# RMS-norm feature sums: split into high and low float32r parts and summed over partitions with two float32r matmuls

A Trainium2 kernel in raw Bass, reviewed for correctness before it was run.

## The reference

~~~python
import jax, jax.numpy as jnp
from jax import lax
import numpy as np
D_MODEL = 1024
BATCH = 1
SEQ = 1024
DEPTH = 2
HEAD_DIM = 64
POOL_WIDTH = D_MODEL // 4
POOL_WINDOWS = (2, 4, 8, 16)
N_POOL_GROUPS = len(POOL_WINDOWS)
POOL_GC = POOL_WIDTH // N_POOL_GROUPS
ATTN_WIDTH = D_MODEL - POOL_WIDTH
N_ATTN_HEADS = ATTN_WIDTH // HEAD_DIM
DIL_PATTERNS = ((128, 1), (512, 4), (2048, 16))
HEADS_PER_PATTERN = N_ATTN_HEADS // len(DIL_PATTERNS)
ROT_DIM = HEAD_DIM // 4
ROPE_THETA = 500000.0
BLK = 128
D_FF = 4 * D_MODEL
PLE_DIM = 256
EPS = 1e-6
def rmsnorm(x, g):
    xf = x.astype(jnp.float32)
    y = xf * lax.rsqrt(jnp.mean(xf * xf, axis=-1, keepdims=True) + EPS)
    return (y * g.astype(jnp.float32)).astype(x.dtype)
def rotary_tables(positions, dtype):
    inv_freq = ROPE_THETA ** (-jnp.arange(0, ROT_DIM, 2, dtype=jnp.float32) / ROT_DIM)
    ang = positions.astype(jnp.float32)[..., None] * inv_freq
    return jnp.cos(ang)[:, :, None, :].astype(dtype), jnp.sin(ang)[:, :, None, :].astype(dtype)
def apply_partial_rotary(x, cos, sin):
    half = ROT_DIM // 2
    x1 = x[..., :half]
    x2 = x[..., half:ROT_DIM]
    rot = jnp.concatenate([x1 * cos - x2 * sin, x2 * cos + x1 * sin], axis=-1)
    return jnp.concatenate([rot, x[..., ROT_DIM:]], axis=-1)
def pool_mixer(u, w, scale):
    B, S, _ = u.shape
    ug = u.reshape(B, S, N_POOL_GROUPS, POOL_GC).astype(jnp.float32)
    c = lax.cumsum(ug, axis=1)
    c0 = jnp.pad(c, ((0, 0), (1, 0), (0, 0), (0, 0)))
    t = jnp.arange(S, dtype=jnp.int32)
    win = jnp.array(POOL_WINDOWS, dtype=jnp.int32)
    lo = jnp.maximum(t[:, None] + 1 - win[None, :], 0)
    c_lo = jnp.take_along_axis(c0, lo[None, :, :, None], axis=1)
    cnt = (t[:, None] + 1 - lo).astype(jnp.float32)
    y = ((c - c_lo) / cnt[None, :, :, None] - ug).astype(u.dtype)
    y = jnp.einsum('bsgc,gcd->bsgd', y, w).reshape(B, S, POOL_WIDTH)
    return y * scale
def dilated_window_attention(q, k, v, window, dil):
    B, S, H, Dh = q.shape
    steps = window // dil
    L = -(-S // (dil * BLK)) * BLK
    pad = L * dil - S
    nb = L // BLK
    def to_strided(a):
        a = jnp.pad(a, ((0, 0), (0, pad), (0, 0), (0, 0)))
        a = a.reshape(B, L, dil, H, Dh).transpose(0, 2, 1, 3, 4)
        return a.reshape(B, dil, nb, BLK, H, Dh)
    def with_prev(a):
        prev = jnp.pad(a[:, :, :-1], ((0, 0), (0, 0), (1, 0), (0, 0), (0, 0), (0, 0)))
        return jnp.concatenate([prev, a], axis=3)
    qs = to_strided(q)
    kb = with_prev(to_strided(k))
    vb = with_prev(to_strided(v))
    s = jnp.einsum('brnqhd,brnkhd->brnhqk', qs, kb,
                   preferred_element_type=jnp.float32) * (HEAD_DIM ** -0.5)
    qi = jnp.arange(nb)[:, None] * BLK + jnp.arange(BLK)[None, :]
    ki = jnp.arange(nb)[:, None] * BLK - BLK + jnp.arange(2 * BLK)[None, :]
    dist = qi[:, :, None] - ki[:, None, :]
    valid = (dist >= 0) & (dist <= steps) & (ki[:, None, :] >= 0)
    s = jnp.where(valid[None, None, :, None], s, -jnp.inf)
    m = jnp.max(s, axis=-1, keepdims=True)
    e = jnp.exp(s - m)
    l = jnp.sum(e, axis=-1, keepdims=True)
    o = jnp.einsum('brnhqk,brnkhd->brnqhd', e / l, vb.astype(jnp.float32))
    lse = (m + jnp.log(l))[..., 0]
    o = o.reshape(B, dil, L, H, Dh).transpose(0, 2, 1, 3, 4).reshape(B, L * dil, H, Dh)[:, :S]
    lse = lse.transpose(0, 1, 2, 4, 3).reshape(B, dil, L, H).transpose(0, 2, 1, 3)
    lse = lse.reshape(B, L * dil, H)[:, :S]
    return o, lse
def dilated_mixer(q, k, v):
    outs, lses = [], []
    for g, (window, dil) in enumerate(DIL_PATTERNS):
        sl = slice(g * HEADS_PER_PATTERN, (g + 1) * HEADS_PER_PATTERN)
        o, lse = dilated_window_attention(q[:, :, sl], k[:, :, sl], v[:, :, sl], window, dil)
        outs.append(o)
        lses.append(lse)
    wts = jax.nn.softmax(jnp.stack(lses, axis=0), axis=0)
    o = jnp.concatenate([outs[g] * wts[g][..., None] for g in range(len(DIL_PATTERNS))], axis=2)
    B, S = q.shape[0], q.shape[1]
    return o.reshape(B, S, ATTN_WIDTH).astype(q.dtype)
def first_inputs(seed: int = 0) -> dict:
    key = jax.random.key(seed)
    ks = jax.random.split(key, 16)
    f32 = jnp.float32
    n_in = POOL_WIDTH + 3 * ATTN_WIDTH
    return {
        "x": jax.random.normal(ks[0], (BATCH, SEQ, D_MODEL), f32),
        "p": jax.random.normal(ks[1], (DEPTH, BATCH, SEQ, PLE_DIM), f32),
        "positions": jnp.broadcast_to(jnp.arange(SEQ, dtype=jnp.int32), (BATCH, SEQ)),
        "norm1": 1.0 + 0.02 * jax.random.normal(ks[2], (DEPTH, D_MODEL), f32),
        "w_in": jax.random.normal(ks[3], (DEPTH, D_MODEL, n_in), f32) * D_MODEL ** -0.5,
        "pool_w": jax.random.normal(ks[4], (DEPTH, N_POOL_GROUPS, POOL_GC, POOL_GC), f32) * POOL_GC ** -0.5,
        "pool_scale": 1.0 + 0.02 * jax.random.normal(ks[5], (DEPTH, POOL_WIDTH), f32),
        "w_out": jax.random.normal(ks[6], (DEPTH, POOL_WIDTH + ATTN_WIDTH, D_MODEL), f32) * (POOL_WIDTH + ATTN_WIDTH) ** -0.5,
        "norm2": 1.0 + 0.02 * jax.random.normal(ks[7], (DEPTH, D_MODEL), f32),
        "w_up": jax.random.normal(ks[8], (DEPTH, D_MODEL, D_FF), f32) * D_MODEL ** -0.5,
        "w_down": jax.random.normal(ks[9], (DEPTH, D_FF, D_MODEL), f32) * D_FF ** -0.5,
        "norm3": 1.0 + 0.02 * jax.random.normal(ks[10], (DEPTH, D_MODEL), f32),
        "w_gate": jax.random.normal(ks[11], (DEPTH, D_MODEL, D_MODEL), f32) * D_MODEL ** -0.5,
        "w_ple": jax.random.normal(ks[12], (DEPTH, PLE_DIM, D_MODEL), f32) * PLE_DIM ** -0.5,
        "final_norm": 1.0 + 0.02 * jax.random.normal(ks[13], (D_MODEL,), f32),
    }
def first_block(x, p, positions, norm1, w_in, pool_w, pool_scale, w_out, norm2, w_up, w_down,
              norm3, w_gate, w_ple, final_norm):
    B, S, _ = x.shape
    cos, sin = rotary_tables(positions, x.dtype)
    h = x
    for i in range(DEPTH):
        hn = rmsnorm(h, norm1[i])
        z = hn @ w_in[i]
        u = z[..., :POOL_WIDTH]
        q, k, v = jnp.split(z[..., POOL_WIDTH:], 3, axis=-1)
        q = apply_partial_rotary(q.reshape(B, S, N_ATTN_HEADS, HEAD_DIM), cos, sin)
        k = apply_partial_rotary(k.reshape(B, S, N_ATTN_HEADS, HEAD_DIM), cos, sin)
        v = v.reshape(B, S, N_ATTN_HEADS, HEAD_DIM)
        pool_out = pool_mixer(u, pool_w[i], pool_scale[i])
        attn_out = dilated_mixer(q, k, v)
        h = h + jnp.concatenate([pool_out, attn_out], axis=-1) @ w_out[i]
        hn = rmsnorm(h, norm2[i])
        h = h + jnp.square(jax.nn.relu(hn @ w_up[i])) @ w_down[i]
        gate = jax.nn.sigmoid(rmsnorm(h, norm3[i]) @ w_gate[i])
        h = h + gate * (p[i] @ w_ple[i])
    return rmsnorm(h, final_norm)
DEPTH_2 = 1
ATT_HEAD_DIM = 64
D_ATT = D_MODEL // 2
N_ATT_HEADS = D_ATT // ATT_HEAD_DIM
D_CONV = D_MODEL // 2
N_CONV_GROUPS = 8
CONV_WIDTH = 31
Q_BLOCK = 128
LN_EPS = 1e-5
GATE_INIT_STD = 0.02
DEEPNORM_ALPHA = (2 * DEPTH_2) ** 0.25
DEEPNORM_BETA = (8 * DEPTH_2) ** -0.25
IN_WIDTHS = (D_ATT, D_ATT, D_ATT, D_ATT, D_CONV, D_CONV, D_CONV, D_MODEL, D_MODEL)
D_IN = sum(IN_WIDTHS)
def _split_points():
    pts, acc = [], 0
    for w in IN_WIDTHS[:-1]:
        acc += w
        pts.append(acc)
    return pts
def layer_norm(x, g, b):
    xf = x.astype(jnp.float32)
    mu = jnp.mean(xf, axis=-1, keepdims=True)
    var = jnp.mean(jnp.square(xf - mu), axis=-1, keepdims=True)
    return ((xf - mu) * lax.rsqrt(var + LN_EPS) * g + b).astype(x.dtype)
def stick_breaking_attention(q, k, v):
    S = q.shape[1]
    scale = ATT_HEAD_DIM ** -0.5
    outs = []
    for blk in range(S // Q_BLOCK):
        q0 = blk * Q_BLOCK
        q1 = q0 + Q_BLOCK
        qb = q[:, q0:q1]
        kb = k[:, :q1]
        vb = v[:, :q1]
        z = jnp.einsum('bthd,bshd->bhts', qb, kb).astype(jnp.float32) * scale
        t_pos = q0 + jnp.arange(Q_BLOCK)[:, None]
        s_pos = jnp.arange(q1)[None, :]
        causal = s_pos < t_pos
        log_fail = jnp.where(causal, jax.nn.log_sigmoid(-z), 0.0)
        later = lax.cumsum(log_fail, axis=3, reverse=True) - log_fail
        w = jnp.where(causal, jnp.exp(jax.nn.log_sigmoid(z) + later), 0.0)
        outs.append(jnp.einsum('bhts,bshd->bthd', w.astype(vb.dtype), vb))
    return jnp.concatenate(outs, axis=1)
def causal_depthwise_conv(u, w, b):
    C = u.shape[-1]
    up = jnp.pad(u, ((0, 0), (CONV_WIDTH - 1, 0), (0, 0)))
    out = lax.conv_general_dilated(up, w[:, None, :].astype(u.dtype), window_strides=(1,), padding='VALID',
                                   dimension_numbers=('NWC', 'WIO', 'NWC'), feature_group_count=C)
    return out + b
def hybrid_layer(x, w_in, b_in, conv_w, conv_b, conv_ln_g, conv_ln_b,
                 w_att_proj, w_conv_proj, b_conv_proj, w_out, ln_g, ln_b):
    B, S, _ = x.shape
    u = jnp.einsum('bsd,de->bse', x, w_in) + b_in
    q, k, v, z_att, glu_a, glu_b, z_conv, g_att, g_conv = jnp.split(u, _split_points(), axis=-1)
    heads = lambda t: t.reshape(B, S, N_ATT_HEADS, ATT_HEAD_DIM)
    att = stick_breaking_attention(heads(q), heads(k), heads(v)).reshape(B, S, D_ATT)
    att_branch = jnp.einsum('bsc,cd->bsd', att * jax.nn.silu(z_att), w_att_proj)
    c = glu_a * jax.nn.sigmoid(glu_b)
    c = causal_depthwise_conv(c, conv_w, conv_b)
    c = jax.nn.silu(layer_norm(c, conv_ln_g, conv_ln_b))
    conv_branch = jnp.einsum('bsc,cd->bsd', c * jax.nn.silu(z_conv), w_conv_proj) + b_conv_proj
    merged = jax.nn.sigmoid(g_att) * att_branch + jax.nn.sigmoid(g_conv) * conv_branch
    y = jnp.einsum('bsd,de->bse', merged, w_out)
    return layer_norm(DEEPNORM_ALPHA * x + y, ln_g, ln_b)
def second_inputs(seed: int = 0) -> dict:
    key = jax.random.key(seed)
    ks = jax.random.split(key, 13)
    L, D = DEPTH_2, D_MODEL
    nrm = lambda k, shape, s: jax.random.normal(k, shape, jnp.float32) * s
    x = nrm(ks[0], (BATCH, SEQ, D), 1.0)
    col_scale = jnp.ones((D_IN,), jnp.float32).at[2 * D_ATT:3 * D_ATT].set(DEEPNORM_BETA)
    w_in = nrm(ks[1], (L, D, D_IN), D ** -0.5) * col_scale
    b_in = nrm(ks[2], (L, D_IN), GATE_INIT_STD)
    conv_w = nrm(ks[3], (L, CONV_WIDTH, D_CONV), CONV_WIDTH ** -0.5)
    conv_b = nrm(ks[4], (L, D_CONV), GATE_INIT_STD)
    conv_ln_g = 1.0 + nrm(ks[5], (L, D_CONV), GATE_INIT_STD)
    conv_ln_b = nrm(ks[6], (L, D_CONV), GATE_INIT_STD)
    w_att_proj = nrm(ks[7], (L, D_ATT, D), D_ATT ** -0.5 * DEEPNORM_BETA)
    w_conv_proj = nrm(ks[8], (L, D_CONV, D), D_CONV ** -0.5 * DEEPNORM_BETA)
    b_conv_proj = nrm(ks[9], (L, D), GATE_INIT_STD)
    w_out = nrm(ks[10], (L, D, D), D ** -0.5 * DEEPNORM_BETA)
    ln_g = 1.0 + nrm(ks[11], (L, D), GATE_INIT_STD)
    ln_b = nrm(ks[12], (L, D), GATE_INIT_STD)
    return {'x': x, 'w_in': w_in, 'b_in': b_in, 'conv_w': conv_w, 'conv_b': conv_b,
            'conv_ln_g': conv_ln_g, 'conv_ln_b': conv_ln_b, 'w_att_proj': w_att_proj,
            'w_conv_proj': w_conv_proj, 'b_conv_proj': b_conv_proj, 'w_out': w_out,
            'ln_g': ln_g, 'ln_b': ln_b}
def second_block(x, w_in, b_in, conv_w, conv_b, conv_ln_g, conv_ln_b,
              w_att_proj, w_conv_proj, b_conv_proj, w_out, ln_g, ln_b):
    for l in range(DEPTH_2):
        x = hybrid_layer(x, w_in[l], b_in[l], conv_w[l], conv_b[l], conv_ln_g[l], conv_ln_b[l],
                         w_att_proj[l], w_conv_proj[l], b_conv_proj[l], w_out[l], ln_g[l], ln_b[l])
    return x
_first_inputs = second_inputs
def second_inputs(seed=0):
    import zlib
    import numpy as np
    out = dict(_first_inputs(seed))
    spreads = {}
    factors = {'b_in': 8.0,
     'conv_b': 8.0,
     'conv_ln_g': 8.0,
     'conv_ln_b': 8.0,
     'b_conv_proj': 8.0,
     'ln_g': 2.829,
     'ln_b': 2.887}
    for name, (base, spread) in spreads.items():
        noise = np.random.default_rng([zlib.crc32(name.encode()), seed]).standard_normal(out[name].shape)
        drawn = base * np.exp(spread * noise) if base else spread * noise
        out[name] = __import__('jax').numpy.asarray(drawn.astype(out[name].dtype))
    for name, factor in factors.items():
        out[name] = (out[name] * factor).astype(out[name].dtype)
    return out
_narrow_inputs = second_inputs
def second_inputs(seed=0):
    out = dict(_narrow_inputs(seed))
    wider = {'conv_ln_g': 6.31, 'conv_ln_b': 6.52, 'ln_g': 3.18, 'ln_b': 3.18}
    for name, times in wider.items():
        mean = out[name].mean()
        out[name] = (mean + times * (out[name] - mean)).astype(out[name].dtype)
    return out
def setup_inputs(seed=0):
    out = dict(first_inputs(seed))
    for name, value in second_inputs(seed + 1).items():
        if name != "x":
            out[name + "_2"] = value
    return out
def reference(
    x, p, positions, norm1, w_in, pool_w, pool_scale, w_out, norm2, w_up, w_down, norm3, w_gate,
    w_ple, final_norm, w_in_2, b_in_2, conv_w_2, conv_b_2, conv_ln_g_2, conv_ln_b_2,
    w_att_proj_2, w_conv_proj_2, b_conv_proj_2, w_out_2, ln_g_2, ln_b_2,
):
    x = first_block(
        x, p, positions, norm1, w_in, pool_w, pool_scale, w_out, norm2, w_up, w_down, norm3,
        w_gate, w_ple, final_norm,
    )
    return second_block(
        x, w_in_2, b_in_2, conv_w_2, conv_b_2, conv_ln_g_2, conv_ln_b_2, w_att_proj_2,
        w_conv_proj_2, b_conv_proj_2, w_out_2, ln_g_2, ln_b_2,
    )
_drawn_inputs = setup_inputs
def setup_inputs(seed=0):
    import zlib
    import numpy as np
    out = dict(_drawn_inputs(seed))
    spreads = {}
    factors = {'norm1': 4.762,
     'pool_scale': 5.034,
     'norm3': 200.0,
     'norm2': 8.0,
     'p': 4.289,
     'w_gate': 6.149,
     'w_ple': 4.282}
    for name, (base, spread) in spreads.items():
        noise = np.random.default_rng([zlib.crc32(name.encode()), seed]).standard_normal(out[name].shape)
        drawn = base * np.exp(spread * noise) if base else spread * noise
        out[name] = __import__('jax').numpy.asarray(drawn.astype(out[name].dtype))
    for name, factor in factors.items():
        out[name] = (out[name] * factor).astype(out[name].dtype)
    return out
~~~

## The kernel before

This version passed the check below.

Parts that the change does not touch are left out, as marked.

~~~python
import math
import numpy as np
import concourse.bass as bass
from concourse import mybir
F32 = mybir.dt.float32
F32R = mybir.dt.float32r
I32 = mybir.dt.int32
ALU = mybir.AluOpType
ACT = mybir.ActivationFunctionType
P = 128
KC = 8
S = 1024
HALF = 512
ROUND = 12582912.0
TWO_PI = 2.0 * math.pi
PI_A = 6.28125
PI_B = float(np.float32(np.round((TWO_PI - PI_A) * 2 ** 20) / 2 ** 20))
PI_C = float(np.float32(TWO_PI - PI_A - PI_B))
BIG = 1.0e30
DEPTH = 2
PART_A, PART_B, FFN, GATE, PANELS = 20, 28, 36, 100, 108
BLOCKS, UP = 8, 4
UNITS = 6
GROUPS = 3
CHUNKS_A, CHUNKS_B = (0, 2, 4, 6, 1), (3, 5, 7)
HALVES = 2 * FFN + 4 * KC
GATE_AT = 2 * FFN
UP_AT = (2 * FFN - 0.5, 2 * FFN - 0.25)
# ... lines 29 to 58 left out
PRODUCTS = [(A11, B11, 0), (S2, T2, 1), (S1, T1, 2), (S3, T3, 3), (A12, B21, 0), (S4, B22, 2), (A22, T4, 3)]
U2, U4, C22, C11, C12, C21, DRAINS = range(7)
LAST = BLOCKS - 1
PLAIN = [(0, 0), (1, 0), (0, 1), (1, 1)]
PRODS, TAKEN = 36 * LAST + 2 * UP + 4 * UP, 32 * LAST + 2 * UP + 4 * UP
# ... lines 64 to 82 left out
HID_SUMS = [(T1, 0), (T1, 1), (T2, 0), (T3, 0), (T4, 0), (T2, 1), (T3, 1), (T4, 1)]
HID_LOWS = [(B11, 0), (T1, 0), (B11, 1), (T1, 1), (B22, 0), (T2, 0), (T3, 0), (B21, 0), (T4, 0),
            (B22, 1), (T2, 1), (T3, 1), (B21, 1), (T4, 1)]
HID_HIGHS = [(B11, 0), (T1, 0), (B11, 1), (T1, 1), (B22, 0), (T2, 0), (T3, 0), (B21, 0), (T4, 0),
             (B22, 1), (T2, 1), (T3, 1), (B21, 1), (T4, 1)]
HID_COPIES = [(T3, 0), (T2, 0), (T3, 1), (T2, 1), (T4, 0), (T4, 1)]
LAST_HIDS = 2 * UP
# ... lines 90 to 98 left out
STEPS, STOPS, LAG = 8, 4, 2
# ... lines 100 to 146 left out
WEAVE = weave()
SIDE_KINDS = ("stat", "turn_v", "pool", "turn_w", "spread", "stat2", "turn_p", "stat3")
SIDE = [job for m in sorted(WEAVE) for _, job in WEAVE[m] if job[0] in SIDE_KINDS]
ROOTS = ("stat", "stat2", "stat3")
SIDE_AT = {job: i for i, job in enumerate(SIDE)}
# ... lines 152 to 168 left out
Y_FIRST = 16
# ... lines 170 to 179 left out
CONV, MERGED = 0, 4
TAPS = 31
# ... lines 182 to 185 left out
SMALL = 9
PAIRS = 4
def half2_no(m, hf):
    return DEPTH * HALVES + (2 * hf + m if m < 2 else 2 * m + hf)
ROUNDS = [(qb, part, min(HALF, P * (qb + 1) - HALF * part)) for qb in range(8) for part in range(1 + qb // 4)]
TURN_LAG, MEET_LAG = 2, 3
# ... lines 192 to 212 left out
XN_PAIRS = [((0, 0), (1, 0)), ((2, 0), (3, 0)), ((0, 1), (1, 1)), ((2, 1), (3, 1)),
            ((4, 0), (5, 0)), ((6, 0), (7, 0)), ((4, 1), (5, 1)), ((6, 1), (7, 1))]
XN_AT = {c: i for i, c in enumerate(c for pair in XN_PAIRS for c in pair)}
# ... lines 216 to 242 left out
def two_blocks(nc, x, p, positions, norm1, w_in, pool_w, pool_scale, w_out, norm2, w_up, w_down,
# ... lines 244 to 246 left out
    D = x.shape[2]
    SCALE = 64 ** -0.5
    ALPHA = 2 ** 0.25
# ... lines 250 to 257 left out
    TILE = 4 * S
# ... lines 259 to 262 left out
    P_lo = place("P_lo", [P, KC, S], F32R)
    at_Q = cursor[0]
    Q_hi = place("Q_hi", [P, KC, S], F32R)
    Q_lo = place("Q_lo", [P, KC, S], F32R)
    w_raw = place("w_raw", [P, 2, KC, P])
    w_hi = place("w_hi", [P, 2, KC, P], F32R)
    at_w_lo = cursor[0]
    w_lo = place("w_lo", [P, 2, KC, P], F32R)
    at_rstd = cursor[0]
    rstd = place("rstd", [P, S])
    at_sumsq = cursor[0]
    sumsq = place("sumsq", [P, S])
    at_ple = cursor[0]
    ple_raw = place("ple_raw", [P, 2, P])
    ple_hi = place("ple_hi", [P, 2, P], F32R)
    ple_lo = place("ple_lo", [P, 2, P], F32R)
    at_tmp = cursor[0]
    tmp = place("tmp", [P, HALF])
    at_spare = cursor[0]
    p_raw = place("p_raw", [P, 4, 256])
    s_half = place("s_half", [P, HALF])
    ident = place("ident", [P, P])
    ones = place("ones", [P, P])
    at_mask = cursor[0]
    mask = place("mask", [P, 2, P])
    pool_bd = place("pool_bd", [P, 2, P])
    gains = place("gains", [P, DEPTH, 3, KC])
    pool_gain = place("pool_gain", [P, DEPTH, 2])
    final_gain = place("final_gain", [P, KC])
    small = place("small", [P, 8])
    first16 = place("first16", [P, 2, 16])
    bias2 = place("bias2", [P, 44])
    taps = place("taps", [P, 4, TAPS])
    conv_par = place("conv_par", [P, 3, 4])
    proj_bias = place("proj_bias", [P, KC])
    neg_mean = place("neg_mean", [P, 8])
# ... lines 299 to 382 left out
    ring = [nc.alloc_psum_tensor(f"ring{i}", [P, S], F32) for i in range(2)]
    aux = [nc.alloc_psum_tensor(f"aux{i}", [P, S], F32) for i in range(2)]
# ... lines 385 to 391 left out
    h_d = nc.dram_tensor("h_scratch", (DEPTH, KC, P, S), F32, kind="Internal").ap()
    stats_d = nc.dram_tensor("stats_scratch", (DEPTH, 2, S, GROUPS, 4), F32, kind="Internal").ap()
    rope_d = nc.dram_tensor("rope_scratch", (4, 8, S), F32, kind="Internal").ap()
# ... lines 395 to 403 left out
    ple_raw_loaded = sem("ple_raw_loaded")
    tables_stored = sem("tables_stored")
    rope_loaded = sem("rope_loaded")
    rows_swapped = [sem(f"rows_swapped{hf}") for hf in range(2)]
    spilled = [sem(f"spilled{k}") for k in range(KC)]
    reloaded = [sem(f"reloaded{k}") for k in range(KC)]
    stats_out = sem("stats_out")
    stats_in = sem("stats_in")
    out_stored = sem("out_stored")
    const_step = sem("const_step")
    consts_made = sem("consts_made")
    eps_made = sem("eps_made")
    w_hi_ready = sem("w_hi_ready")
    w_ready = sem("w_ready")
    ple_hi_ready = sem("ple_hi_ready")
    ple_ready = sem("ple_ready")
    mix_step = sem("mix_step")
    mix_done = sem("mix_done")
    rope_set = sem("rope_set")
    swap_cleared = sem("swap_cleared")
    attn_consts = sem("attn_consts")
    sel_step = sem("sel_step")
    x_turned = sem("x_turned")
    half_done = sem("half_done")
    prod_done = sem("prod_done")
# ... lines 429 to 450 left out
    p_ready = sem("p_ready")
    rooted = sem("rooted")
    v_taken = sem("v_taken")
    exped = sem("exped")
    probs_taken = sem("probs_taken")
    attn_taken = sem("attn_taken")
    shares_exped = sem("shares_exped")
    rows_hi_ready = sem("rows_hi_ready")
    sigmoided = sem("sigmoided")
    table_step = sem("table_step")
    half_free = sem("half_free")
    summed = sem("summed")
    rstd_ready = sem("rstd_ready")
    source_ready = sem("source_ready")
    roped = sem("roped")
    scaled = sem("scaled")
    rotated = sem("rotated")
    masked = sem("masked")
    max_ready = sem("max_ready")
    share_step = sem("share_step")
    rows_lo_ready = sem("rows_lo_ready")
    shared = sem("shared")
    gated = sem("gated")
    panel_done = sem("panel_done")
    slot_free = sem("slot_free")
# ... lines 476 to 534 left out
    ALL = DEPTH * PANELS
    def rotation_tile(unit, hf):
        return tmp if unit == 0 and hf else s_half
    ROTATIONS = 4 * UNITS
    STATS = 6
# ... lines 540 to 589 left out
    def _(sp):
# ... lines 591 to 671 left out
        for l in range(DEPTH):
            for n in range(PANELS):
# ... lines 674 to 694 left out
                if n == GATE - 2 * UP + 2:
                    sp.wait_ge(side_done, side_no(l, "turn_p", 1, 0) + 1)
                    load_p(l, 1)
                load(g + 3)
# ... lines 699 to 743 left out
    def _(pool):
        g = nc.gpsimd
        const_done = mix_count = hi_made = 0
        def const_settled(steps=1):
            nonlocal const_done
            const_done += steps
            pool.wait_ge(const_step, const_done)
        g.memset(ident[:], 0.0).then_inc(const_step, 1)
        const_settled()
        g.affine_select(out=ident[:], in_=ident[:], compare_op=ALU.not_equal, fill=1.0, base=0, pattern=[[-1, P]], channel_multiplier=1).then_inc(consts_made, 1)
        g.memset(small[:, 0:1], 1e-6).then_inc(const_step, 1)
        const_settled()
        g.memset(ones[:], 1.0).then_inc(eps_made, 1)
        pool.wait_ge(eps_made, 1)
        one = ones[:, 0:1].rearrange("p (a b) -> p a b", a=1)
        def split(n):
            nonlocal hi_made
            slot, kc = n % 2, chunks_of(n)
            pool.wait_ge(raw_loaded[slot], raw_count(n))
            if n - 2 >= ALL + G_ATT:
                pool.wait_ge(panel_done, n - 2 - ALL - G_ATT + 1)
            elif n - 2 >= ALL:
                pool.wait_ge(half_done, half2_no(n - 2 - ALL, 1) + 1)
            elif n >= 2:
                weights_done(pool, n - 2)
            at = (kc + 1) // 2
            for part, ks in enumerate((slice(0, at), slice(at, kc))):
# ... lines 771 to 773 left out
                pool.wait_ge(w_hi_ready, hi_made)
                g.tensor_tensor(w_lo[:, slot, ks], w_raw[:, slot, ks], w_hi[:, slot, ks].bitcast(F32), ALU.subtract).then_inc(w_ready, 1)
        def split_pair(n):
            slot, nth, buf, raw = n % 2, pair_no(n), pair_no(n) % 2, pair_raw(n)
# ... lines 778 to 783 left out
            g.tensor_tensor(s1, a21, a22, ALU.add).then_inc(s_made, 1)
            g.tensor_tensor(s3, a11, a21, ALU.subtract).then_inc(s_made, 1)
            pool.wait_ge(s_made, 4 * nth + 1)
            g.tensor_tensor(s2, s1, a11, ALU.subtract).then_inc(s_made, 1)
            pool.wait_ge(s_made, 4 * nth + 3)
            g.tensor_tensor(s4, a12, s2, ALU.subtract).then_inc(s_made, 1)
            pool.wait_ge(pair_hi, 3 * nth + 1)
            g.tensor_tensor(row1_lo[buf][:], raw[:, :, 0:P], row1_hi[buf][:].bitcast(F32), ALU.subtract).then_inc(row1_ready, 1)
            pool.wait_ge(pair_hi, 3 * nth + 2)
            g.tensor_tensor(a22_lo[buf][:], a22, a22_hi[buf][:].bitcast(F32), ALU.subtract).then_inc(w_ready, 1)
            pool.wait_ge(pair_hi, 3 * nth + 3)
            pool.wait_ge(s_made, 4 * nth + 4)
            g.tensor_tensor(w_lo[:, slot], w_sums[:, slot], w_hi[:, slot].bitcast(F32), ALU.subtract).then_inc(w_ready, 1)
        def split_ple(l, f):
            at = l * KC + f
# ... lines 799 to 804 left out
            pool.wait_ge(ple_hi_ready, at + 1)
            g.tensor_tensor(ple_lo[:], ple_raw[:], ple_hi[:].bitcast(F32), ALU.subtract).then_inc(ple_ready, 1)
        def lower_p(l, c, hf):
            at = (slice(None), 6 + c, half_cols(hf))
            pool.wait_ge(p_hi_ready, p_no(l, c, hf) + 1)
            g.tensor_tensor(P_lo[at], p_turned[:, c], P_hi[at].bitcast(F32), ALU.subtract).then_inc(p_ready, 1)
        def mixed():
            nonlocal mix_count
            mix_count += 1
            pool.wait_ge(mix_step, mix_count)
        def window(dst, src, w, part=slice(0, P)):
            g.tensor_tensor(dst[part, 0:w], src[part, 0:w], ones[part, 0:w], ALU.mult).then_inc(mix_step, 1)
            mixed()
            g.tensor_tensor(dst[part, w:S], src[part, w:S], src[part, 0:S - w], ALU.add).then_inc(mix_step, 1)
# ... lines 819 to 821 left out
        def mixing(l, i):
# ... lines 823 to 826 left out
            elif i in (1, 4):
                g.tensor_tensor(bb[narrow, :], a[narrow, :], ones[narrow, 0:1].broadcast_to([64, S]), ALU.mult).then_inc(mix_step, 1)
                mixed()
                c = i // 4
# ... lines 831 to 834 left out
            elif i == 2:
                g.tensor_tensor(pool_u[:, 0], a, pool_u[:, 0], ALU.subtract).then_inc(mix_done, 1)
                pool.wait_ge(mix_done, 2 * l + 1)
                window(a, pool_u[:, 1], 1)
# ... lines 839 to 842 left out
            else:
                g.tensor_tensor(pool_u[:, 1], a, pool_u[:, 1], ALU.subtract).then_inc(mix_done, 1)
        def prepare(l):
            for k in range(2):
# ... lines 847 to 852 left out
        def attention_consts(l):
            if l:
                pool.wait_ge(side_done, side_no(l - 1, "turn_p", 1, 1) + 1)
            g.tensor_copy(mask_pair[:], mask[:, 1]).then_inc(sel_step, 1)
            pool.wait_ge(sel_step, 5 * l + 1)
# ... lines 858 to 949 left out
        def split_rows(u):
# ... lines 951 to 959 left out
            for i in range(2):
                k = 2 * (u % 4) + i
                hi, lo, raw = rows_split(w_hi, rows2_hi, k), rows_split(w_lo, rows2_lo, k), rows_raw(u)[:, i]
                g.tensor_tensor(hi, raw, ones[:, 0:1].broadcast_to([P, HALF]), ALU.mult).then_inc(w_hi_ready, 1)
                hi_made += 1
                pool.wait_ge(w_hi_ready, hi_made)
                g.tensor_tensor(lo, raw, hi.bitcast(F32), ALU.subtract).then_inc(w_ready, 1)
        def add_x(c):
            if c < 4:
# ... lines 969 to 990 left out
    def _(pe):
        t = nc.tensor
        def triple(o, wh, wl, xh, xl, first, last):
            t.matmul(o, wh, xh, start=first, stop=False)
            t.matmul(o, wh, xl, start=False, stop=False)
# ... lines 996 to 1017 left out
        def side_starts(l, *job):
# ... lines 1019 to 1023 left out
            if kind in ROOTS:
                pe.wait_ge(rooted, stat_no(l, ROOTS.index(kind), *args) + 1)
            elif kind == "turn_v":
                pe.wait_ge(v_taken, v_no(l, *args) + 1)
            elif kind == "pool":
                pe.wait_ge(source_ready, source_no(l, POOLED, *args) + 1)
            elif kind == "turn_w":
                pe.wait_ge(rows_lo_ready, 2 * (2 * l + args[0]) + args[1] + 1)
            elif kind == "spread":
                pe.wait_ge(shared, 6 * (2 * l + args[0]) + 3 * args[1] + args[2] + 1)
            else:
                pe.wait_ge(p_copied, p_no(l, *args) + 1)
        def sum_features(l, hf, squares_summed, *job):
            side_starts(l, *job)
            pe.wait_ge(summed, squares_summed)
            t.matmul(side, ones[:], sumsq[:, half_cols(hf)], start=True, stop=True).then_inc(side_done, 1)
        def turn_v(l, unit, b):
            side_starts(l, "turn_v", unit, b)
            pe.wait_ge(half_free, half_no(l, 4 + 3 * unit, 1) + 1)
            for j in range(4):
                mm = t.transpose(side[:, j * P:j * P + P], v_feat[:, (4 * b + j) * P:(4 * b + j) * P + P], ident[:])
            mm.then_inc(side_done, 1)
        def turn_probs(l, unit, j):
            g, no = unit % GROUPS, step_no(l, unit, j)
            pe.wait_ge(exped, 2 * no + 2)
            if no >= 2:
                pe.wait_ge(probs_taken, no - 1)
            for e in range(2):
# ... lines 1052 to 1066 left out
        def score_block(l, unit, j):
            g, buf, no, at = unit % GROUPS, unit % 2, step_no(l, unit, j), j % 2 * 256
            if j == 0:
                pe.wait_ge(rotated, l * ROTATIONS + 4 * unit + 4)
                if unit == 0:
                    pe.wait_ge(summed, sum_no(l, Y_HN2, 0, 0))
            if no and j % 2 == 0:
                pe.wait_ge(masked, 2 * no)
# ... lines 1075 to 1093 left out
        def mix_channels(l, c, hf):
            side_starts(l, "pool", c, hf)
            pe.wait_ge(mix_done, 2 * l + 2)
            pe.wait_ge(pool_bd_loaded, 64 * (l + 1))
            t.matmul(side, pool_bd[:, c], pool_u[:, c, half_cols(hf)], start=True, stop=True).then_inc(side_done, 1)
        def turn_w(l, c, hf):
            side_starts(l, "turn_w", c, hf)
            pe.wait_ge(share_step, 8 * (2 * l + c) + 8)
            for j in range(4):
                mm = t.transpose(side[0:6, j * P:j * P + P], weights[:, 4 * hf + j].rearrange("p g e -> p (g e)"), ident[:])
            mm.then_inc(side_done, 1)
        def spread(l, c, hf, g):
            side_starts(l, "spread", c, hf, g)
            pe.wait_ge(rows_lo_ready, 2 * (2 * l + c) + hf + 1)
            pe.wait_ge(attn_consts, l + 1)
            pe.wait_ge(sel_step, 5 * l + 5)
            t.matmul(side, sel[:, g], rows[:], start=True, stop=True).then_inc(side_done, 1)
        def turn_p(l, c, hf):
            side_starts(l, "turn_p", c, hf)
            pe.wait_ge(p_loaded, 16 * (2 * l + hf + 1))
            for b in range(4):
                mm = t.transpose(side[:, b * P:b * P + P], p_raw[:, b, c * P:c * P + P], ident[:])
            mm.then_inc(side_done, 1)
        def woven(l, m, k):
            for at, job in WEAVE.get(m, ()):
                if at != k:
                    continue
                kind, args = job[0], job[1:]
                if kind == "stat":
                    sum_features(l, args[0], sum_no(l - 1, Y_HN1, 7, args[0]) + 1 if l else KC * (args[0] + 1), *job)
                elif kind == "stat2":
                    sum_features(l, args[0], sum_no(l, Y_HN2, 7, args[0]) + 1, *job)
                elif kind == "stat3":
                    sum_features(l, args[0], max(sum_no(l, Y_HN3, i, args[0]) for i in range(KC)) + 1, *job)
                elif kind == "turn_v":
                    turn_v(l, *args)
                elif kind == "step":
                    attention_stop(l, unit_parts(*args))
                elif kind == "pool":
                    mix_channels(l, *args)
                elif kind == "turn_w":
                    turn_w(l, *args)
                elif kind == "spread":
                    spread(l, *args)
                elif kind == "turn_p":
                    turn_p(l, *args)
# ... lines 1140 to 1254 left out
        for i in range(6):
            turn_x(i)
        pe.wait_ge(eps_made, 1)
        for l in range(DEPTH):
            for m in range(4):
# ... lines 1260 to 1276 left out
        def turn_v2(c, b):
            if c == 0:
                pe.wait_ge(rooted, stat_no(DEPTH, 0, 1) + 1)
            else:
                pe.wait_ge(z_taken, 24 * c)
# ... lines 1282 to 1315 left out
                pe.wait_ge(half_free, half2_no(QKV + 3 * c + 1, 1) + 1)
            first = S - P * (qb + 1) + HALF * part
            for e in range(2):
                rows = slice(64 * e, 64 * e + 64)
                mm = t.matmul(score_bank[:, e, 0:n], q2[buf][rows, qb * P:qb * P + P], k2[buf][rows, first:first + n], start=True, stop=True)
            mm.then_inc(z_scored, 1)
        def woven2(m2, k):
            for at, job in WEAVE2.get(m2, ()):
                if at != k:
                    continue
                kind, args = job[0], job[1:]
                if kind == "stat":
                    sum_features(DEPTH, args[0], sum_no(DEPTH - 1, Y_HN1, 7, args[0]) + 1, *job)
                elif kind == "turn_v2":
                    turn_v2(*args)
                else:
                    for c, u in step_parts(*args):
                        if TURN_LAG <= u < len(ROUNDS) + TURN_LAG:
                            turn_weights(c, u - TURN_LAG)
                    for c, u in step_parts(*args):
                        if meets_after(u) is not None:
                            meet(c, meets_after(u))
                    for c, u in step_parts(*args):
                        if u < len(ROUNDS):
                            score(c, u)
# ... lines 1341 to 1401 left out
        def turn_x2(nh, t):
# ... lines 1403 to 1408 left out
            for i in range(4):
# ... lines 1410 to 1413 left out
                nc.tensor.matmul(t_out, x_tokens(c, t), ident[:], start=(i == 0), stop=False, is_transpose=True, skip_group_check=True)
        def add_rows(t_, k, last=False):
            hi, lo = merged_hi[:, k, t_ * P:t_ * P + P], merged_lo[:, k, t_ * P:t_ * P + P]
            wh, wl = rows_split(w_hi, rows2_hi, k), rows_split(w_lo, rows2_lo, k)
# ... lines 1418 to 1817 left out
    def _(dve):
# ... lines 1819 to 1824 left out
        def angles():
# ... lines 1826 to 1836 left out
            for part in (PI_A, PI_B, PI_C):
                v.scalar_tensor_tensor(ang[:], turns[:], -part, ang[:], ALU.mult, ALU.add).then_inc(table_step, 1)
                table_settled()
            v.tensor_scalar(ang[:], ang[:], limit, -limit, ALU.min, ALU.max).then_inc(table_step, 1)
            table_settled()
            v.scalar_tensor_tensor(turns[:], ang[:], -1.0, ang[:], ALU.mult, ALU.max).then_inc(table_step, 1)
            table_settled()
            v.tensor_scalar(turns[:], turns[:], -1.0, math.pi / 2, ALU.mult, ALU.add).then_inc(table_step, 1)
            table_settled()
        def add_square(k, hf, y, no, first=None):
            cols = half_cols(hf)
            dve.wait_ge(squared, y + 1)
            if k == 0 if first is None else first:
                v.tensor_copy(sumsq[:, cols], squares[y % 2]).then_inc(summed, 1)
            else:
                dve.wait_ge(summed, no)
                v.tensor_tensor(sumsq[:, cols], squares[y % 2], sumsq[:, cols], ALU.add).then_inc(summed, 1)
        def lower(hi, lo, gain, k, hf, no):
            cols = half_cols(hf)
            dve.wait_ge(hi_ready, no + 1)
            v.scalar_tensor_tensor(lo[:, k, cols], h[:, k, cols], gain[:, k:k + 1], hi[:, k, cols].bitcast(F32), ALU.mult, ALU.subtract)\
                .then_inc(source_ready, 1)
        dve.wait_ge(gain0_loaded, 16)
        for hf in range(2):
            for k in range(KC):
                if k % 2:
                    i = KC * hf + k
                    dve.wait_ge(x_turned, i + 1)
                    v.tensor_copy(h[:, k, half_cols(hf)], x_banks[1]).then_inc(x_taken_dve, 1)
                for at in (k - 2, k - 1) if k % 2 else ():
                    if at >= 0:
                        lower(P_hi, P_lo, gains[:, 0, 0], at, hf, KC * hf + at)
            lower(P_hi, P_lo, gains[:, 0, 0], KC - 1, hf, KC * hf + KC - 1)
        for k in range(KC):
            add_square(k, 0, k, k)
        def invert(l, i, hf):
            cols = half_cols(hf)
            dve.wait_ge(rooted, stat_no(l, i, hf) + 1)
            v.reciprocal(rstd[:, cols], rstd[:, cols]).then_inc(rstd_ready, 1)
        def scale_rope(l, hf):
            cols = half_cols(hf)
            dve.wait_ge(rope_loaded, 64 * (l + 1))
            dve.wait_ge(rope_set, 2 * (l + 1))
            dve.wait_ge(rstd_ready, stat_no(l, 0, hf) + 1)
            v.tensor_tensor(rope_c[:, cols], rope_c[:, cols], rstd[:, cols], ALU.mult).then_inc(roped, 1)
            v.tensor_tensor(rope_s[:, cols], rope_s[:, cols], rstd[:, cols], ALU.mult).then_inc(roped, 1)
        def take_pool_input(l, n, hf):
            no = half_no(l, n, hf)
            cols = half_cols(hf)
            dve.wait_ge(rstd_ready, stat_no(l, 0, hf) + 1)
            dve.wait_ge(half_done, no + 1)
            v.tensor_tensor(pool_u[:, n, cols], bank[half_bank_no(no)], rstd[:, cols], ALU.mult).then_inc(half_free, 1)
# ... lines 1889 to 1911 left out
        def take_v(l, unit, hf):
            no, g, cols = half_no(l, 4 + 3 * unit, hf), unit % GROUPS, half_cols(hf)
            if unit and hf == 0:
                dve.wait_ge(side_done, side_no(l, "turn_v", unit - 1, 1) + 1)
            dve.wait_ge(half_done, no + 1)
            v.tensor_tensor(half_pattern(v_feat[:], g, hf), half_tokens(bank[half_bank_no(no)], g), half_tokens(rstd[:, cols], g), ALU.mult).then_inc(half_free, 1)
# ... lines 1918 to 1926 left out
        def take_scores(l, unit, s):
# ... lines 1928 to 1932 left out
            for e in range(2):
                v.tensor_tensor_reduce(out=probs[:, s % 2, e, 0:n], in0=scores[e][:, s % 2 * 256:s % 2 * 256 + n], in1=m, scale=1.0, scalar=-3.0e38,
                                       op0=ALU.add, op1=ALU.max, accum_out=row_stat[:, unit, s, e:e + 1]).then_inc(masked, 1)
            dve.wait_ge(masked, 2 * at + 2)
            v.tensor_scalar(neg_max[:, s % 2], row_stat[:, unit, s, 0:2], -SCALE, None, ALU.mult).then_inc(max_ready, 1)
# ... lines 1938 to 1943 left out
        def share_weights(l, c):
# ... lines 1945 to 1949 left out
            dve.wait_ge(stats_in, 16 * (2 * l + c + 1))
            v.tensor_tensor(top[:], read_back[:, :, 0, 0:2], read_back[:, :, 1, 0:2], ALU.max).then_inc(share_step, 1)
            dve.wait_ge(share_step, first + 1)
            v.tensor_tensor(top[:], top[:], read_back[:, :, 2, 0:2], ALU.max).then_inc(share_step, 1)
            dve.wait_ge(share_step, first + 2)
            v.tensor_tensor(share[:], read_back[:, :, :, 0:2], peak, ALU.subtract).then_inc(share_step, 1)
            dve.wait_ge(shares_exped, 2 * l + c + 1)
            v.tensor_tensor(shared_sum[:], share[:], read_back[:, :, :, 2:4], ALU.mult).then_inc(share_step, 1)
# ... lines 1958 to 1965 left out
        def lower_rows(l, c, hf):
            at = 2 * (2 * l + c) + hf
            dve.wait_ge(rows_hi_ready, at + 1)
            v.tensor_tensor(rows_lo, side[0:6, :], rows_hi.bitcast(F32), ALU.subtract).then_inc(rows_lo_ready, 1)
        def weigh(l, c, hf, g):
            cols, at = half_cols(hf), 6 * (2 * l + c) + 3 * hf + g
            no = source_no(l, SHARED1 if c else SHARED0, g, hf)
            if hf == 0:
                dve.wait_ge(attn_taken, step_no(l, 3 * c + g, STEPS - 1) + 1)
            dve.wait_ge(side_done, side_no(l, "spread", c, hf, g) + 1)
            v.tensor_tensor(attn[c][:, g, cols], side, attn[c][:, g, cols], ALU.mult).then_inc(shared, 1)
            dve.wait_ge(hi_ready, no + 1)
# ... lines 1978 to 2002 left out
        def take_hidden(l, b, r, s, hf):
# ... lines 2004 to 2008 left out
            def lower_of(x, source):
                dve.wait_ge(hid_high, hid_no(HID_HIGHS, l, b, x, i) + 1)
                v.tensor_tensor(hid_lo[x][:, i], source, hid_hi[x][:, i].bitcast(F32), ALU.subtract).then_inc(hid_ready, 1)
            dve.wait_ge(rstd_ready, stat_no(l, 1, hf) + 1)
            dve.wait_ge(prod_done, prod_no(l, b, r, hf) + 1)
            dve.wait_ge(squared, y)
            if r == 0 and s == 0 and b:
                dve.wait_ge(drained, drain_no(l, b, 0, 0))
            v.scalar_tensor_tensor(tmp[:], ffn_banks[ffn_use(b, r, hf) % 5], 0.0, rstd[:, half_cols(hf)], ALU.max, ALU.mult).then_inc(drained, 1)
            dve.wait_ge(squared, y + 1)
            if r < 2 and s == 0:
                lower_of(B11, square_bank)
            elif r < 2:
                copied(T3)
                v.tensor_tensor(low(T1), low(T3), other, ALU.subtract).then_inc(hid_sum, 1)
                copied(T2)
                lower_of(T1, low(T1))
            elif s == 0:
                dve.wait_ge(hid_high, hid_no(HID_HIGHS, l, b, B22, i) + 1)
                copied(T2)
                v.tensor_tensor(low(T2), square_bank, low(T2), ALU.subtract).then_inc(hid_sum, 1)
                lower_of(B22, square_bank)
                copied(T3)
                v.tensor_tensor(low(T3), square_bank, low(T3), ALU.subtract).then_inc(hid_sum, 1)
                copied(T4)
                lower_of(T2, low(T2))
                lower_of(T3, low(T3))
            else:
                dve.wait_ge(hid_high, hid_no(HID_HIGHS, l, b, B21, i) + 1)
                copied(T4)
                v.tensor_tensor(low(T4), square_bank, low(T4), ALU.subtract).then_inc(hid_sum, 1)
                lower_of(B21, square_bank)
                lower_of(T4, low(T4))
        def take_last(l, r, hf):
# ... lines 2043 to 2045 left out
            if r == 0 and hf == 0:
                dve.wait_ge(drained, drain_no(l, LAST, 0, 0))
            v.scalar_tensor_tensor(tmp[:], ffn_banks[ffn_use(LAST, r, hf) % 5], 0.0, rstd[:, half_cols(hf)], ALU.max, ALU.mult).then_inc(drained, 1)
            dve.wait_ge(hid_high, last_hid_no(HID_HIGHS, l, r, hf) + 1)
            v.tensor_tensor(hid_lo[x][:, r % 2], squares[y % 2], hid_hi[x][:, r % 2].bitcast(F32), ALU.subtract).then_inc(hid_ready, 1)
        def add_plain(l, i):
            (f, hf), (j, k) = HN3_ORDER[i], divmod(i, 4)
# ... lines 2053 to 2096 left out
            added_before(C12)
            v.tensor_tensor(h0[:, c1], h0[:, c1], u4[:], ALU.add).then_inc(h_added, 1)
            done(6)
            v.tensor_tensor(u2[:], u2[:], to[3], ALU.add).then_inc(drained, 1)
            took(C21)
            added_before(C21)
            v.tensor_tensor(h1[:, c0], h1[:, c0], u2[:], ALU.add).then_inc(h_added, 1)
        def lower_h(l, parts):
            for f, hf in parts:
                pair_ended(dve, l, f, hf)
                y, no = y_no(l, Y_HN3, f, hf), sum_no(l, Y_HN3, f, hf)
                add_square(f, hf, y, no, first=(f == 0))
                lower(Q_hi, Q_lo, gains[:, l, 2], f, hf, source_no(l, HN3, f, hf))
        def add_to(l, n, hf, dst, old):
            no = half_no(l, n, hf)
            dve.wait_ge(half_done, no + 1)
            v.tensor_tensor(dst, bank[half_bank_no(no)], old, ALU.add).then_inc(half_free, 1)
        angles()
        for l in range(DEPTH):
            for hf in range(2):
                invert(l, 0, hf)
                for n in range(2):
                    take_pool_input(l, n, hf)
                if l == 0 and hf == 0:
                    for k in range(KC):
                        add_square(k, 1, KC + k, KC + k)
            for hf in range(2):
                scale_rope(l, hf)
            for n in range(2, PART_A):
                unit, i = divmod(n - 2, 3)
                for hf in range(2):
                    woven(l, 2 * n + hf)
                    if i < 2:
                        take_qk(l, unit, i, hf)
                    else:
                        take_v(l, unit, hf)
            for f in range(KC):
                for hf in range(2):
                    woven(l, 2 * (PART_A + f) + hf)
                    cols = half_cols(hf)
                    if hf == 0:
                        dve.wait_ge(reloaded[f], 16 * (l + 1))
                    dst = h[:, f, cols] if f < 2 else hx[:, f - 2, cols]
                    add_to(l, PART_A + f, hf, dst, dst)
            def sum_and_lower(i):
                f, hf = divmod(i, 2)
                add_square(f, hf, y_no(l, Y_HN2, f, hf), sum_no(l, Y_HN2, f, hf))
                lower(Q_hi, Q_lo, gains[:, l, 1], f, hf, source_no(l, HN2, f, hf))
            for f in range(KC):
                for hf in range(2):
                    cols = half_cols(hf)
                    dve.wait_ge(half_free, half_no(l, PART_A + f, hf) + 1)
                    add_to(l, PART_B + f, hf, h[:, f, cols], h[:, f, cols] if f < 2 else hx[:, f - 2, cols])
                    if f or hf:
                        sum_and_lower(2 * f + hf - 1)
            sum_and_lower(2 * KC - 1)
            for b in range(LAST):
                for r in range(UP):
                    for s, hf in enumerate(up_order(b, r)):
                        if b == 0 and r == 0:
# ... lines 2157 to 2168 left out
            for f in range(KC):
                for hf in range(2):
                    no, cols, at = half_no(l, GATE + f, hf), half_cols(hf), 2 * KC * l + 2 * f + hf
                    woven(l, no - l * HALVES)
                    dve.wait_ge(rstd_ready, stat_no(l, 2, hf) + 1)
                    dve.wait_ge(half_done, no + 1)
                    if at:
                        dve.wait_ge(gated, at)
                    v.tensor_tensor(tmp[:], bank[half_bank_no(no)], rstd[:, cols], ALU.mult).then_inc(half_free, 1)
                    dve.wait_ge(sigmoided, at + 1)
                    dve.wait_ge(half_done, half_no(l, GATE + f, hf, 1) + 1)
                    v.tensor_tensor(tmp[:], bank[half_bank_no(no + 1)], tmp[:], ALU.mult).then_inc(half_free, 1)
                    dve.wait_ge(half_free, half_no(l, GATE + f, hf, 1) + 1)
                    v.tensor_tensor(h[:, f, cols], h[:, f, cols], tmp[:], ALU.add).then_inc(gated, 1)
                    add_square(f, hf, y_no(l, Y_HN1, f, hf), sum_no(l, Y_HN1, f, hf))
                    for k in (f,) if f < 6 else (6, 7) if f == 7 else ():
                        lower(P_hi, P_lo, norm1_gain(l + 1), k, hf, source_no(l, HN1, k, hf))
        def low_part2(lo, hi, src, source):
            dve.wait_ge(hi2_ready, source + 1)
            v.tensor_tensor(lo, src, hi.bitcast(F32), ALU.subtract).then_inc(source2_ready, 1)
        def normalise(pair):
            for k, hf in XN_PAIRS[pair]:
                cols = half_cols(hf)
                dve.wait_ge(rstd_ready, stat_no(DEPTH, 0, hf) + 1)
                dve.wait_ge(gated, 2 * KC * DEPTH)
                v.scalar_tensor_tensor(h[:, k, cols], h[:, k, cols], final_gain[:, k:k + 1], rstd[:, cols], ALU.mult, ALU.mult).then_inc(normed, 1)
            for k, hf in XN_PAIRS[pair]:
                cols = half_cols(hf)
                dve.wait_ge(xn_hi_ready, XN_AT[k, hf] + 1)
                v.tensor_tensor(Q_lo[:, k, cols], h[:, k, cols], Q_hi[:, k, cols].bitcast(F32), ALU.subtract).then_inc(xn_ready, 1)
        def take_glu(f, hf):
            no, cols = half2_no(2 * f, hf), half_cols(hf)
# ... lines 2201 to 2247 left out
        def scan(c, r):
# ... lines 2249 to 2258 left out
            for e in range(2):
# ... lines 2260 to 2262 left out
                else:
                    v.tensor_tensor_scan(left[:, e, at:at + m], factor, not_yet[:, 0:m], 1.0, ALU.mult, ALU.max).then_inc(z_scanned, 1)
            dve.wait_ge(z_beta, nth + 1)
            dve.wait_ge(z_masked, blocks_masked(c, r))
# ... lines 2267 to 2410 left out
_INS = ["x", "p", "positions", "norm1", "w_in", "pool_w", "pool_scale", "w_out", "norm2", "w_up", "w_down", "norm3",
# ... lines 2412 to 2419 left out
def kernel(**inputs):
# ... lines 2421 to 2424 left out
    for name in _INS:
        a = np.ascontiguousarray(inputs[name])
        arrays[f"in_{name}"] = a
        args.append(nc.dram_tensor(f"in_{name}", a.shape, mybir.dt.from_np(a.dtype), kind="ExternalInput").ap())
    arrays["rates"] = rotary_rates()
    args.append(nc.dram_tensor("rates", (P, 1), F32, kind="ExternalInput").ap())
    out = nc.dram_tensor("out", (1, S, P * KC), F32, kind="ExternalOutput").ap()
# ... lines 2432 to 2435 left out
~~~

## The change

The sum of squares over the partitions was a full-precision float32 matmul of `ones` with `sumsq`. The new version lets VectorE split each finished half of `sumsq` into a rounded high part and a remainder, both float32r, and TensorE adds the two in PSUM against a float32r matrix of ones. This should keep nearly full precision, since multiplying by one is exact, while leaving the float32 matmul path. To need no more SBUF, the high part is laid over `rstd`, which is about to be rewritten, and the low part replaces `sumsq` in place.

~~~diff
--- before.py
+++ after.py
@@ -271,8 +271,10 @@
     at_rstd = cursor[0]
     rstd = place("rstd", [P, S])
     at_sumsq = cursor[0]
     sumsq = place("sumsq", [P, S])
+    sum_hi = place("sum_hi", [P, S], F32R, at=at_rstd)
+    sum_lo = place("sum_lo", [P, S], F32R, at=at_sumsq)
     at_ple = cursor[0]
     ple_raw = place("ple_raw", [P, 2, P])
     ple_hi = place("ple_hi", [P, 2, P], F32R)
     ple_lo = place("ple_lo", [P, 2, P], F32R)
@@ -281,9 +283,11 @@
     at_spare = cursor[0]
     p_raw = place("p_raw", [P, 4, 256])
     s_half = place("s_half", [P, HALF])
     ident = place("ident", [P, P])
+    at_ones = cursor[0]
     ones = place("ones", [P, P])
+    ones_r = place("ones_r", [P, P], F32R, at=at_ones)
     at_mask = cursor[0]
     mask = place("mask", [P, 2, P])
     pool_bd = place("pool_bd", [P, 2, P])
     gains = place("gains", [P, DEPTH, 3, KC])
@@ -412,8 +416,9 @@
     out_stored = sem("out_stored")
     const_step = sem("const_step")
     consts_made = sem("consts_made")
     eps_made = sem("eps_made")
+    ones_set = sem("ones_set")
     w_hi_ready = sem("w_hi_ready")
     w_ready = sem("w_ready")
     ple_hi_ready = sem("ple_hi_ready")
     ple_ready = sem("ple_ready")
@@ -459,8 +464,10 @@
     sigmoided = sem("sigmoided")
     table_step = sem("table_step")
     half_free = sem("half_free")
     summed = sem("summed")
+    sum_high = sem("sum_high")
+    sum_ready = sem("sum_ready")
     rstd_ready = sem("rstd_ready")
     source_ready = sem("source_ready")
     roped = sem("roped")
     scaled = sem("scaled")
@@ -752,9 +759,11 @@
         const_settled()
         g.affine_select(out=ident[:], in_=ident[:], compare_op=ALU.not_equal, fill=1.0, base=0, pattern=[[-1, P]], channel_multiplier=1).then_inc(consts_made, 1)
         g.memset(small[:, 0:1], 1e-6).then_inc(const_step, 1)
         const_settled()
-        g.memset(ones[:], 1.0).then_inc(eps_made, 1)
+        g.memset(ones[:], 1.0).then_inc(ones_set, 1)
+        pool.wait_ge(ones_set, 1)
+        g.tensor_tensor(ones_r[:], ones[:], ones[:], ALU.mult).then_inc(eps_made, 1)
         pool.wait_ge(eps_made, 1)
         one = ones[:, 0:1].rearrange("p (a b) -> p a b", a=1)
         def split(n):
             nonlocal hi_made
@@ -1032,12 +1041,14 @@
             elif kind == "spread":
                 pe.wait_ge(shared, 6 * (2 * l + args[0]) + 3 * args[1] + args[2] + 1)
             else:
                 pe.wait_ge(p_copied, p_no(l, *args) + 1)
-        def sum_features(l, hf, squares_summed, *job):
+        def sum_features(l, i, hf, *job):
+            cols = half_cols(hf)
             side_starts(l, *job)
-            pe.wait_ge(summed, squares_summed)
-            t.matmul(side, ones[:], sumsq[:, half_cols(hf)], start=True, stop=True).then_inc(side_done, 1)
+            pe.wait_ge(sum_ready, stat_no(l, i, hf) + 1)
+            t.matmul(side, ones_r[:], sum_hi[:, cols], start=True, stop=False)
+            t.matmul(side, ones_r[:], sum_lo[:, cols], start=False, stop=True).then_inc(side_done, 1)
         def turn_v(l, unit, b):
             side_starts(l, "turn_v", unit, b)
             pe.wait_ge(half_free, half_no(l, 4 + 3 * unit, 1) + 1)
             for j in range(4):
@@ -1119,13 +1130,13 @@
                 if at != k:
                     continue
                 kind, args = job[0], job[1:]
                 if kind == "stat":
-                    sum_features(l, args[0], sum_no(l - 1, Y_HN1, 7, args[0]) + 1 if l else KC * (args[0] + 1), *job)
+                    sum_features(l, 0, args[0], *job)
                 elif kind == "stat2":
-                    sum_features(l, args[0], sum_no(l, Y_HN2, 7, args[0]) + 1, *job)
+                    sum_features(l, 1, args[0], *job)
                 elif kind == "stat3":
-                    sum_features(l, args[0], max(sum_no(l, Y_HN3, i, args[0]) for i in range(KC)) + 1, *job)
+                    sum_features(l, 2, args[0], *job)
                 elif kind == "turn_v":
                     turn_v(l, *args)
                 elif kind == "step":
                     attention_stop(l, unit_parts(*args))
@@ -1324,9 +1335,9 @@
                 if at != k:
                     continue
                 kind, args = job[0], job[1:]
                 if kind == "stat":
-                    sum_features(DEPTH, args[0], sum_no(DEPTH - 1, Y_HN1, 7, args[0]) + 1, *job)
+                    sum_features(DEPTH, 0, args[0], *job)
                 elif kind == "turn_v2":
                     turn_v2(*args)
                 else:
                     for c, u in step_parts(*args):
@@ -1850,8 +1861,14 @@
                 v.tensor_copy(sumsq[:, cols], squares[y % 2]).then_inc(summed, 1)
             else:
                 dve.wait_ge(summed, no)
                 v.tensor_tensor(sumsq[:, cols], squares[y % 2], sumsq[:, cols], ALU.add).then_inc(summed, 1)
+        def split_sum(l, i, hf, last):
+            cols = half_cols(hf)
+            dve.wait_ge(summed, last + 1)
+            v.tensor_copy(sum_hi[:, cols], sumsq[:, cols]).then_inc(sum_high, 1)
+            dve.wait_ge(sum_high, stat_no(l, i, hf) + 1)
+            v.tensor_tensor(sum_lo[:, cols], sumsq[:, cols], sum_hi[:, cols].bitcast(F32), ALU.subtract).then_inc(sum_ready, 1)
         def lower(hi, lo, gain, k, hf, no):
             cols = half_cols(hf)
             dve.wait_ge(hi_ready, no + 1)
             v.scalar_tensor_tensor(lo[:, k, cols], h[:, k, cols], gain[:, k:k + 1], hi[:, k, cols].bitcast(F32), ALU.mult, ALU.subtract)\
@@ -1868,8 +1885,9 @@
                         lower(P_hi, P_lo, gains[:, 0, 0], at, hf, KC * hf + at)
             lower(P_hi, P_lo, gains[:, 0, 0], KC - 1, hf, KC * hf + KC - 1)
         for k in range(KC):
             add_square(k, 0, k, k)
+        split_sum(0, 0, 0, KC - 1)
         def invert(l, i, hf):
             cols = half_cols(hf)
             dve.wait_ge(rooted, stat_no(l, i, hf) + 1)
             v.reciprocal(rstd[:, cols], rstd[:, cols]).then_inc(rstd_ready, 1)
@@ -2105,8 +2123,10 @@
             for f, hf in parts:
                 pair_ended(dve, l, f, hf)
                 y, no = y_no(l, Y_HN3, f, hf), sum_no(l, Y_HN3, f, hf)
                 add_square(f, hf, y, no, first=(f == 0))
+                if f == KC - 1:
+                    split_sum(l, 2, hf, no)
                 lower(Q_hi, Q_lo, gains[:, l, 2], f, hf, source_no(l, HN3, f, hf))
         def add_to(l, n, hf, dst, old):
             no = half_no(l, n, hf)
             dve.wait_ge(half_done, no + 1)
@@ -2119,8 +2139,9 @@
                     take_pool_input(l, n, hf)
                 if l == 0 and hf == 0:
                     for k in range(KC):
                         add_square(k, 1, KC + k, KC + k)
+                    split_sum(0, 0, 1, 2 * KC - 1)
             for hf in range(2):
                 scale_rope(l, hf)
             for n in range(2, PART_A):
                 unit, i = divmod(n - 2, 3)
@@ -2140,8 +2161,10 @@
                     add_to(l, PART_A + f, hf, dst, dst)
             def sum_and_lower(i):
                 f, hf = divmod(i, 2)
                 add_square(f, hf, y_no(l, Y_HN2, f, hf), sum_no(l, Y_HN2, f, hf))
+                if f == KC - 1:
+                    split_sum(l, 1, hf, sum_no(l, Y_HN2, f, hf))
                 lower(Q_hi, Q_lo, gains[:, l, 1], f, hf, source_no(l, HN2, f, hf))
             for f in range(KC):
                 for hf in range(2):
                     cols = half_cols(hf)
@@ -2180,8 +2203,10 @@
                     v.tensor_tensor(tmp[:], bank[half_bank_no(no + 1)], tmp[:], ALU.mult).then_inc(half_free, 1)
                     dve.wait_ge(half_free, half_no(l, GATE + f, hf, 1) + 1)
                     v.tensor_tensor(h[:, f, cols], h[:, f, cols], tmp[:], ALU.add).then_inc(gated, 1)
                     add_square(f, hf, y_no(l, Y_HN1, f, hf), sum_no(l, Y_HN1, f, hf))
+                    if f == KC - 1:
+                        split_sum(l + 1, 0, hf, sum_no(l, Y_HN1, f, hf))
                     for k in (f,) if f < 6 else (6, 7) if f == 7 else ():
                         lower(P_hi, P_lo, norm1_gain(l + 1), k, hf, source_no(l, HN1, k, hf))
         def low_part2(lo, hi, src, source):
             dve.wait_ge(hi2_ready, source + 1)
~~~

## The check

The check is the build for the chip, then a run in the instruction-level simulator with its race detector on. The run must end, and the outputs must be finite and agree with the reference within bounds. The ways it can end:

A. it passes
B. a data race: two accesses to the same memory (SBUF, PSUM or DRAM) that nothing orders, a PSUM bank conflict among them
C. a semaphore race: a wait that different increments can meet, or an increment or clear that is not ordered with a wait and can change what the wait sees
D. deadlock or hang: instructions wait on each other for ever, whether the build finds the cycle, the simulator stops, or the run times out
E. NaN or inf turns up in an output or on the way
F. wrong values: finite, but they differ from the reference by more than the check allows
G. a read of memory that was never written or still holds another tile's data, or an access out of bounds
H. the build refuses the kernel: no space, an operand or instruction that the hardware rules do not allow, or a check of the builder such as low-precision accumulation
I. the chip stops the program with an error

## The review, before the run

**`sum_hi` over `rstd` (highest risk).** `split_sum` now destroys `rstd[:, cols]` before the root rewrites it, so every reader of the old value must be finished.
- - Layer 0, statistic 0: no root of the same half has run yet. The `hf=1` split falls inside the `hf=0` trip and touches only columns 512..1023, while `take_pool_input(l, n, 0)` reads 0..511.
- - Statistic 1: the old value is read by the pool inputs, `scale_rope` and `take_v`. All precede the PART_B loop, where `dve.wait_ge(half_free, half_no(l, PART_A + f, hf) + 1)` covers their increments.
- Statistic 2: `take_hidden` and `take_last` read it. The `f == 7` output needs every hidden product, so those reads are over.
- Next statistic 0: the split follows the gate's `tmp` product for the same half, and the wait on `half_free` covers that read. At `f=7, hf=0` only columns 0..511 are lost; `hf=1` reads the others.

**`sum_lo` over `sumsq`.** The subtraction is elementwise at identical addresses and 4-byte widths. The `sum_high` wait orders its read of `sum_hi`. The next overwrite of `sumsq` comes after the matching `invert`, which waits on `rooted`, and so after the matmuls.

**TensorE to root.** `side_done` sits on the second matmul. Matmuls complete in program order, so the first has also finished reading `sum_hi` when the root writes `rstd`. It is the same single-increment pattern as the last transpose in `turn_v`.

**Counts.** `sum_high` and `sum_ready` have one producer. With `STATS = 6`, splits come as (0,0,0), (0,0,1), (0,1,·), (0,2,·), (1,0,·) and so on to (2,0,·): 14 in all. That fits `stat_no(l, i, hf) + 1`, including `stat_no(DEPTH, 0, hf)` = 12 and 13. The waits on `summed` are 8 and 16 at the start and `sum_no(...) + 1` later; increments of `summed` are unchanged.

**Is `f == KC - 1` last in HN3?** The old wait took `max(sum_no(l, Y_HN3, i, ...))`, which hints at another order. If a later `f` followed, it would add onto the remainder. `HN3_ORDER` is elided, but `divmod(i, 4)` and `PLAIN` suggest four outputs per panel, with 7 in the last panel. That holds whether the pair is (2j, 2j+1) or (j, j+4), and half 0 precedes half 1. `first=(f == 0)` also fits this.

**Deadlock.** Each split directly follows the add that TensorE used to wait for, and waits only on VectorE increments. No new cycle appears.

**`ones_r`.** It is made in place after `ones_set`. `eps_made` moves to the final write, so TensorE's `pe.wait_ge(eps_made, 1)` and GpSimd's own wait cover it. The value 1.0 is exact.

**PSUM.** The output is 512 fp32 columns, one bank. `start=True, stop=False` then `start=False, stop=True` are adjacent, so no other group opens between them.

**dtypes and numerics.** Both operands are float32r and each has a float32r writer. If the VectorE copy rounds on writing float32r, as a float32r destination should, hi plus lo keeps about all of the fp32 mantissa. If it did not round, the remainder would be zero and precision would rest on the matmul. All squares are finite and non-negative.

**Least trusted place.** The aliasing at `at_rstd` deserves the least trust. That label existed before, so other elided tensors lie there. `angles()` runs on VectorE right after `split_sum(0, 0, 0, KC - 1)`; if `ang` or `turns` lay on `rstd`, it would overwrite `sum_hi` before TensorE reads it. The large Q area is the likelier home for start-up scratch, and the other uses are probably in the second block, after `normalise`. No visible line shows a conflict.

Chances: A 77%, B 8%, C 1%, D 2%, E 1%, F 6%, G 1%, H 4%, I 0%.

Forecast: A

## The result

The version read memory that it had not written, or went out of bounds.

~~~text
RuntimeError: Attempt to read data for sbuf tensor ones_68 (id: 25) accessed memory that's potentially conflicting with
  - ones_r_69 (line 257, 
~~~

## The repair

A later version passed the same check. Against the failing version:

~~~diff
--- before.py
+++ after.py
@@ -278,21 +278,20 @@
     ple_raw = place("ple_raw", [P, 2, P])
     ple_hi = place("ple_hi", [P, 2, P], F32R)
     ple_lo = place("ple_lo", [P, 2, P], F32R)
     at_tmp = cursor[0]
     tmp = place("tmp", [P, HALF])
     at_spare = cursor[0]
     p_raw = place("p_raw", [P, 4, 256])
     s_half = place("s_half", [P, HALF])
     ident = place("ident", [P, P])
-    at_ones = cursor[0]
-    ones = place("ones", [P, P])
-    ones_r = place("ones_r", [P, P], F32R, at=at_ones)
+    ones_r = place("ones_r", [P, P], F32R)
+    ones = ones_r[:].bitcast(F32)
     at_mask = cursor[0]
     mask = place("mask", [P, 2, P])
     pool_bd = place("pool_bd", [P, 2, P])
     gains = place("gains", [P, DEPTH, 3, KC])
     pool_gain = place("pool_gain", [P, DEPTH, 2])
     final_gain = place("final_gain", [P, KC])
     small = place("small", [P, 8])
     first16 = place("first16", [P, 2, 16])
     bias2 = place("bias2", [P, 44])
~~~

## Why

**The fault.** The change placed two separate tensors on the same bytes:

`ones = place("ones", [P, P])`
`ones_r = place("ones_r", [P, P], F32R, at=at_ones)`

GpSimd then writes them one after the other. `g.memset(ones[:], 1.0)` fills the bytes through `ones`. After the wait on `ones_set`, `g.tensor_tensor(ones_r[:], ones[:], ones[:], ALU.mult)` writes all of them again through `ones_r`. From there the last writer of every byte is `ones_r`, and no line shown writes through `ones` again.

The kernel keeps reading `ones`, however. The next line but one defines `one = ones[:, 0:1].rearrange(...)`. `window` multiplies by `ones[part, 0:w]`, `mixing` by `ones[narrow, 0:1].broadcast_to([64, S])`, and `split_rows` by `ones[:, 0:1].broadcast_to([P, HALF])`. Such a read names one tensor while the bytes were last written as another. The simulator refuses this read, of bytes that belong to another tensor's data, and its message, as far as it is shown, names this pair: a read of `ones_68` that is "potentially conflicting with" `ones_r_69`.

**Why the other two overlays are different.** `sum_hi` lies on `rstd` and `sum_lo` on `sumsq` in the same way, and the repair leaves both, so overlap alone is not what is refused. As far as the lines shown allow a judgement, these bytes are handed back by a write through the older name before the older name is read again. `add_square` begins each half with `v.tensor_copy(sumsq[:, cols], squares[y % 2])`. For `rstd`, `invert` waits on `rooted` before reading, and the root, whose line is left out, presumably writes it. `ones` is a constant that is set once and read throughout, so nothing hands it back.

**The repair.** Two added lines do the work:

`ones_r = place("ones_r", [P, P], F32R)`
`ones = ones_r[:].bitcast(F32)`

Only one tensor now exists. `ones` is an fp32 view of it, so the memset, the multiplication and every later read name the same owner. Removing `at_ones` is part of the same step, since the second placement that needed it is gone. Every changed line of the repair belongs to this one fix.

**Cure or silence.** The repair changes no instruction, no wait and no intended byte. The matrix holds 1.0 after the memset and 1.0 after the multiplication. As far as the code shows, the refused read would have returned 1.0. The repair therefore gives the bytes one owner, as the check demands. It does not correct a wrong value.

**Not settled.** The message is cut off, so it does not show which instruction made the refused read. A product in `split` that uses `one`, if there is one, is a likely candidate, but those lines are left out. The in-place multiplication, which reads `ones` while it writes `ones_r`, is a less likely one: `split_sum` reads `sumsq` while it writes `sum_lo` over the same bytes, and the repaired version passes with that. The repaired kernel still performs that multiplication, through one tensor.

## On a chip

Probably no harm: the chip would read whatever the bytes hold, and the code puts 1.0 there both times, with waits on `ones_set` and `eps_made` ordering the two writes and GpSimd's later reads. This rests on the code shown, which elsewhere also reads float32r bytes as fp32 through `.bitcast(F32)`; no chip run is shown.

## The review in hindsight

The step that went wrong is "`ones_r`. It is made in place after `ones_set`. … The value 1.0 is exact." It checked order and value and raised nothing against the overlay. It never listed the reads of `ones` that follow, and never asked which tensor owns the bytes at those reads.

The printed code would have shown it. `one = ones[:, 0:1]` stands just below the new write, and `window`, `mixing` and `split_rows` all read `ones` later, while no printed line writes it again. For `sumsq` the review did look for the next overwrite; the same question put to `ones` finds none in the printed code.

The place named as least trusted was the overlay at `at_rstd`, which the repair keeps unchanged. Letter G was given 1%.

## What to carry to other kernels

When two tensors are placed on the same address, list for each name every read and the last write before it, and see that this write went through the same name. Equal bytes are not enough for the simulator, which tracks the owner as well as the value. A buffer that is rewritten through its old name before its next use under that name meets this test, but the rewrite must also be ordered after the last reads through the other name. A constant that is set once and needed under two dtypes whose bytes agree, as 1.0 in float32 and float32r is meant to here, can be one tensor with a bitcast view, as in the repair; a bitcast converts nothing.
